# A change to a kernel

A Trainium2 kernel in raw Bass. Each change is traced through the code before it is run; then its result is given, and at the end why.

## The inputs

From the reference program:

~~~python
D_MODEL = 2048
BATCH = 1
SEQ = 256
DEPTH = 2
CHUNK = 64
Q_BLOCK = 128
FOX_HEAD_DIM = 128
FOX_HEADS = D_MODEL // (2 * FOX_HEAD_DIM)
FOX_WIDTH = FOX_HEADS * FOX_HEAD_DIM
CONV_CHANNELS = D_MODEL - FOX_WIDTH
CONV_WIDTH = 31
IN0_WIDTH = 3 * FOX_WIDTH + FOX_HEADS + 2 * CONV_CHANNELS
GDN_HEAD_DIM = 128
GDN_QK_HEADS = D_MODEL // GDN_HEAD_DIM
GDN_V_HEADS = 2 * GDN_QK_HEADS
GDN_QK_WIDTH = GDN_QK_HEADS * GDN_HEAD_DIM
GDN_V_WIDTH = GDN_V_HEADS * GDN_HEAD_DIM
GDN_QKV_WIDTH = 2 * GDN_QK_WIDTH + GDN_V_WIDTH
SHORT_CONV = 4
IN1_WIDTH = GDN_QKV_WIDTH + GDN_V_WIDTH + 2 * GDN_V_HEADS
D_FF = -(-8 * D_MODEL // (3 * 256)) * 256
N_EVEN = (DEPTH + 1) // 2
N_ODD = DEPTH // 2
NORM_EPS = 1e-6
kernel_name = "hybrid_fox_conformer_gdn_trunk"
~~~

The reference program's inputs, by name, type and shape:

~~~text
x: float32 [1, 256, 2048]
norm_mix0: float32 [1, 2048]
w_in0: float32 [1, 2048, 5128]
fgate_bias0: float32 [1, 8]
conv_w0: float32 [1, 31, 1024]
conv_b0: float32 [1, 1024]
conv_ln_g0: float32 [1, 1024]
conv_ln_b0: float32 [1, 1024]
w_out0: float32 [1, 2048, 2048]
norm_mix1: float32 [1, 2048]
w_in1: float32 [1, 2048, 12352]
short_conv1: float32 [1, 4, 8192]
a_log1: float32 [1, 32]
dt_bias1: float32 [1, 32]
o_norm1: float32 [1, 128]
w_out1: float32 [1, 4096, 2048]
norm_ffn: float32 [2, 2048]
w_gate: float32 [2, 2048, 5632]
w_up: float32 [2, 2048, 5632]
w_down: float32 [2, 5632, 2048]
final_norm: float32 [2048]
~~~

## The kernel

This version passes the check below. Parts that the changes do not touch are left out, as marked.

~~~python
import math
from contextlib import ExitStack
import concourse.bass as bass
from concourse import mybir
F32 = mybir.dt.float32
F32R = mybir.dt.float32r
BF16 = mybir.dt.bfloat16
ALU = mybir.AluOpType
ACT = mybir.ActivationFunctionType
AX = mybir.AxisListType
P = 128
T = 256
TT = T // P
D = 2048
KT = D // P
GW = 512
GM = GW // P
# ... lines 18 to 24 left out
GLU_COL = F_COL + HEADS0
# ... lines 26 to 29 left out
SV = V_HEADS // SETS
BA_COL = 12288
DFF = 5632
G_MIX0, G_MIX1, G_FFN0, G_FFN1, G_FINAL = 0, 16, 32, 48, 64
CB, LG, LB, ON, NVEC = 80, 88, 96, 104, 105
NORM_COL = (G_MIX0, G_FFN0, G_MIX1, G_FFN1, G_FINAL)
class Group:
    def __init__(self, w, col, rhs, kind, kc=4, row=0, step=0, at=0, norm=None, k0=0):
        self.w, self.col, self.rhs, self.kind = w, col, rhs, kind
        self.kc, self.row, self.step, self.at, self.norm, self.k0 = kc, row, step, at, norm, k0
# ... lines 40 to 68 left out
def plan():
# ... lines 70 to 88 left out
    segs = [Segment("glu", 2, [Group("in0", GLU_COL, "x", "glu_val", step=GW, norm=0),
# ... lines 90 to 99 left out
    at = resid = pair = scaled = conv = silu = summed = 0
# ... lines 101 to 109 left out
        s.resid, s.pair = resid, pair
# ... lines 111 to 114 left out
def trunk(nc, x, norm_mix0, w_in0, fgate_bias0, conv_w0, conv_b0, conv_ln_g0, conv_ln_b0, w_out0,
# ... lines 116 to 122 left out
    segs = plan()
# ... lines 124 to 126 left out
    n_groups = sum(s.n * len(s.groups) for s in segs)
    ctx = ExitStack()
    with ctx:
# ... lines 130 to 134 left out
        def sb(name, shape, dt=F32, at=None):
            size = 2 if dt == BF16 else 4
            for s in shape[1:]:
                size *= s
            if at is None:
                at = region((size + 31) // 32 * 32)
            return nc.alloc_sbuf_tensor_at(name, shape, dt, offset=base + at)
# ... lines 142 to 150 left out
        xT = sb("xT", [P, KT, T], at=r_at)
# ... lines 152 to 155 left out
        gt = sb("gt", [P, GM, T], at=ut_at + 4096)
        tmp = sb("tmp", [P, 2, T])
        sq_acc = sb("sq_acc", [P, T])
        sq_one = sb("sq_one", [P, T])
        rms = sb("rms", [P, T])
        rstd = sb("rstd", [P, T])
        ident = sb("ident", [P, P])
        ones = sb("ones", [P, P])
        triu = sb("triu", [P, P])
        mask_fox = sb("mask_fox", [P, P])
        vec = sb("vec", [P, NVEC])
# ... lines 167 to 169 left out
        bias = sb("bias", [P, 72])
        eps = sb("eps", [P, 4])
        small = sb("small", [P, 2, 64])
        rms_c = sb("rms_c", [P, TT])
        rstd_c = sb("rstd_c", [P, TT])
        h1 = h_at + 32768
        qT = sb("qT", [P, HEADS0, T], at=h1)
        kT = sb("kT", [P, HEADS0, T], at=h1 + 8192)
        v_tok = sb("v_tok", [P, HEADS0, TT, P], at=h1 + 16384)
        ncT = sb("ncT", [HEADS0, T], at=h1 + 24576)
        logf = sb("logf", [P, TT, HEADS0], at=h1 + 25600)
        cq = sb("cq", [P, TT, HEADS0], at=h1 + 25664)
        mx = sb("mx", [P, 2, TT], at=h1 + 25728)
        rsum = sb("rsum", [P, 2, TT], at=h1 + 25760)
        rinv = sb("rinv", [P, 2, TT], at=h1 + 25792)
        sp = [sb(f"sp{n}", [P, 64], at=h1 + 28672 + 256 * n) for n in range(8)]
        u_pad = sb("u_pad", [P, CT, CONV_W - 1 + T], at=h_at + 16384)
        u_sq = sb("u_sq", [P, CT, T], at=x_at)
        prod = sb("prod", [P, 2, CT - CONV_DVE, T], at=ut_at)
        conv = sb("conv", [P, CT, T], at=xn_at)
# ... lines 190 to 195 stand in the diff
        wsm_s = sb("wsm_s", [P, KT, P], F32R, at=h1 + 20480)
        qk_in = sb("qk_in", [P, 2, SQ, T], at=h_at)
        ys = sb("ys", [P, SQ, T], at=h_at + 4096)
# ... lines 199 to 225 left out
        ctx.enter_context(nc.sbuf_tensor("arena", [P, top[0] // 4], F32))
        acc = ctx.enter_context(nc.psum_tensor("acc", [P, GM, GW], F32))
        aux = [ctx.enter_context(nc.psum_tensor(f"aux{n}", [P, 512], F32)) for n in range(4)]
        def sem(name):
            return ctx.enter_context(nc.semaphore(name))
        raw_in = [sem(f"raw_in{n}") for n in range(NCH)]
        hi_ready, lo_ready, w_used = sem("hi_ready"), sem("lo_ready"), sem("w_used")
        acc_ready, tmp_ready, acc_free = sem("acc_ready"), sem("tmp_ready"), sem("acc_free")
        const_in, x_in, const_step, const_pe, const_cp = (sem(n) for n in
            ("const_in", "x_in", "const_step", "const_pe", "const_cp"))
        x_trans, x_copied = sem("x_trans"), sem("x_copied")
        resid_added, sq_made, sq_added = sem("resid_added"), sem("sq_made"), sem("sq_added")
        ss_ready, rms_ready, rstd_ready = sem("ss_ready"), sem("rms_ready"), sem("rstd_ready")
        xn_ready, xsh_ready, xs_ready = sem("xn_ready"), sem("xsh_ready"), sem("xs_ready")
        gate_silu, h_prod, h_hi, h_ready = sem("gate_silu"), sem("h_prod"), sem("h_hi"), sem("h_ready")
        wsm_in, wsm_hi, wsm_lo, wsm_mm = [sem(f"wsm_in{n}") for n in range(2)], sem("wsm_hi"), sem("wsm_lo"), sem("wsm_mm")
        sp_dve, sp_act = sem("sp_dve"), sem("sp_act")
        fox_pe0, fox_cp = sem("fox_pe0"), sem("fox_cp")
        glu_sig, glu_made, conv_step = sem("glu_sig"), sem("glu_made"), sem("conv_step")
        conv_start, conv_act, conv_added = sem("conv_start"), sem("conv_act"), sem("conv_added")
        ln_pe, ln_dve, ln_act = sem("ln_pe"), sem("ln_dve"), sem("ln_act")
        fx_scores, fx_turned, fx_out = sem("fx_scores"), sem("fx_turned"), sem("fx_out")
        fx_biased, fx_masked, fx_max, fx_exp = sem("fx_biased"), sem("fx_masked"), sem("fx_max"), sem("fx_exp")
        fx_recip, fx_normed, fx_copied = sem("fx_recip"), sem("fx_normed"), sem("fx_copied")
        fx_hi, fx_lo, ln_hi, ln_lo = sem("fx_hi"), sem("fx_lo"), sem("ln_hi"), sem("ln_lo")
        gg_pe, gg_dve, gg_act = sem("gg_pe"), sem("gg_dve"), sem("gg_act")
        sc_step, conv_silu = sem("sc_step"), sem("conv_silu")
        l2_act, l2_pe, l2_dve = sem("l2_act"), sem("l2_pe"), sem("l2_dve")
        gd_pe = [sem(f"gd_pe{a}") for a in range(SQ)]
        gd_dve = [sem(f"gd_dve{a}") for a in range(SQ)]
        gd_act = [sem(f"gd_act{a}") for a in range(SQ)]
        gd_pool, inv_dve, rms_o = sem("gd_pool"), sem("inv_dve"), sem("rms_o")
        rows_out, rows_in = sem("rows_out"), sem("rows_in")
        ld_out, ld_in, xd_out, xd_in = sem("ld_out"), sem("ld_in"), sem("xd_out"), sem("xd_in")
        pool_mark, act_mark = sem("pool_mark"), sem("act_mark")
# ... lines 261 to 267 stand in the diff
            before = None
            for s in segs:
                last = len(s.groups) - 1
# ... lines 271 to 298 left out
        def resid_no(here):
            return here.s.resid + (here.g.at if here.s.name == "in1_last" else here.i)
# ... lines 301 to 309 left out
        def diag8(t):
            return t[:].rearrange("p (d r) -> p d r", d=4)[:, :, 0:256].rearrange("p d (j c) -> p d j c", c=32)
        def square(t, r, c, n):
# ... lines 313 to 325 stand in the diff
                for c in range(NCH):
                    if not is_first(G):
                        sp_e.wait_ge(lo_ready, 8 * G + 2 * c - 6)
                    r0 = g.row + c * g.kc * P
# ... lines 330 to 339 stand in the diff
            steps = [0]
            def link(ins):
                steps[0] += 1
                ins.then_inc(const_step, 1)
                pool.wait_ge(const_step, steps[0])
# ... lines 345 to 347 left out
            link(pool.memset(ident[:], 0.0))
            select(ident[:], [[-1, P]], 0, 1, fill=1.0, op=ALU.not_equal)
            link(pool.memset(ones[:], 1.0))
            link(pool.memset(triu[:], 1.0))
            select(triu[:], [[1, P]], 0, -1)
            link(pool.memset(mask_fox[:], 0.0))
            select(mask_fox[:], [[-1, P]], 0, 1, fill=NEG)
# ... lines 355 to 370 stand in the diff
            def post(here):
                s, i, g, G = here.s, here.i, here.g, here.G
                if g.kind == "resid":
                    R = resid_no(here)
                    for m in range(GM):
                        pool.wait_ge(acc_free, 4 * G + m + 1)
                        apart(pool)
                        row = resid_row(here, m)
                        nc.gpsimd.tensor_tensor(row, row, ut[:, m], ALU.add).then_inc(resid_added, 1)
                    if g.norm is not None:
                        for m in range(GM):
                            n = 16 * g.norm + 4 * i + m
                            pool.wait_ge(resid_added, 4 * R + m + 1)
                            pool.wait_ge(sq_added, n)
# ... lines 385 to 391 stand in the diff
                    nc.gpsimd.tensor_tensor(u_pad[:, 4 * i:4 * i + 4, CONV_W - 1:], gt[:], ut[:],
                                            ALU.mult).then_inc(glu_made, 1)
                if g.kind == "up":
# ... lines 395 to 397 left out
                    nc.gpsimd.tensor_tensor(ut[:], gt[:], ut[:], ALU.mult).then_inc(h_prod, 1)
# ... lines 399 to 408 left out
            def visit(here, before, kc):
# ... lines 410 to 414 left out
                if here.starts and g.kind == "resid" and g.norm is not None:
                    pool.wait_ge(ss_ready, g.norm)
                    pool.memset(sq_acc[:], 0.0).then_inc(sq_zeroed, 1)
                    pool.wait_ge(sq_zeroed, g.norm)
# ... lines 419 to 447 left out
        def scalar_program(act):
            def split_hi(G, c, kc, h):
                if kc == 1 and h == 1:
                    return
                act.wait_ge(raw_in[c], 16 * G + 16)
                if not (isinstance(G, int) and G == 0 and c < 2):
                    if c == 1:
                        act.wait_ge(acc_ready, 4 * G)
                    else:
                        act.wait_ge(w_used, 3 * G + (c - 1 if c else 0))
                k = slice(0, min(2, kc)) if h == 0 else slice(2, kc)
                nc.scalar.activation(w_hi[:, c % 2, k], raw[:, c, k], ACT.Copy).then_inc(hi_ready, 2 if kc == 1 else 1)
            def sums(G, m):
                act.wait_ge(acc_ready, 4 * G + m + 1)
                if not (is_first(G) and m < 2):
                    act.wait_ge(acc_free, 4 * G + m - 1)
                nc.scalar.activation(tmp[:, m % 2], acc[:, m, T:2 * T], ACT.Copy).then_inc(tmp_ready, 1)
            def values(here, m):
                if m % 2:
# ... lines 467 to 469 left out
                    nc.scalar.activation(v_tok[:, 4 * here.i:4 * here.i + 4, t, :],
                                         acc[:, 2 * t, :].rearrange("p (h c) -> p h c", h=4), ACT.Copy,
                                         scale=rstd_c[:, t:t + 1]).then_inc(acc_free, 2)
            def post(here):
                s, i, g, G = here.s, here.i, here.g, here.G
                if g.kind == "gate":
                    act.wait_ge(scaled, here.scaled + 1)
                    nc.scalar.activation(gt[:], gt[:], ACT.Silu).then_inc(gate_silu, 1)
                if g.kind == "glu_gate":
                    act.wait_ge(scaled, here.scaled + 1)
                    nc.scalar.activation(gt[:], gt[:], ACT.Sigmoid).then_inc(glu_sig, 1)
                if g.kind == "resid" and g.norm in (1, 2, 3):
# ... lines 482 to 484 left out
                    nc.scalar.activation(xs[:, bass.ds(4 * i, 4), 0, :], xn[:, 0], ACT.Copy).then_inc(xsh_ready, 1)
            def og_upper(c0, count, src):
                for c in range(c0, c0 + count):
# ... lines 488 to 490 left out
                    nc.scalar.activation(dst[:, k:k + 4, 0, :], src[:, a:a + 4], ACT.Copy).then_inc(og_hi, 1)
            rows = [(norm_mix0, G_MIX0, 16), (norm_mix1, G_MIX1, 16), (norm_ffn, G_FFN0, 32),
                    (final_norm, G_FINAL, 16), (conv_b0, CB, 8), (conv_ln_g0, LG, 8), (conv_ln_b0, LB, 8),
                    (o_norm1, ON, 1)]
            for src, r, n in rows:
                flat = src if len(src.shape) == 1 else src.rearrange("a b -> (a b)")
                act.dma_start(vrow[r:r + n, 0, :], flat.rearrange("(a b) -> a b", b=P)).then_inc(const_in, 16)
            cw = conv_w0[0].rearrange("w (c p) -> (w c) p", p=P)
            act.dma_start(vrow[0:124, 1, :], cw[0:124]).then_inc(const_in, 16)
            act.dma_start(vrow[0:124, 2, :], cw[124:248]).then_inc(const_in, 16)
            sw = short_conv1[0].rearrange("w (c p) -> (w c) p", p=P)
            act.dma_start(vrow[:, 3, :], sw[0:128]).then_inc(const_in, 16)
            act.dma_start(vrow[:, 4, :], sw[128:256]).then_inc(const_in, 16)
            act.dma_start(brow[:, 0:8], fgate_bias0).then_inc(const_in, 16)
            act.dma_start(brow[:, 8:40], a_log1).then_inc(const_in, 16)
# ... lines 506 to 527 stand in the diff
                if s.name == "qkv" and i == 1 and b == 0:
                    steps[0] = fox_act(act)
                if s.name == "out0b" and here.starts:
# ... lines 531 to 544 left out
                for c in range(NCH):
                    def split(h):
                        if c < NCH - 1:
                            split_hi(G, c + 1, g.kc, h)
                        elif kc:
                            split_hi(G + 1, 0, kc, h)
# ... lines 551 to 554 left out
                    if c == 3 and before is not None and before.g.kind.startswith("gdn"):
                        silu_act(act, before)
                    if s.name == "in1_last" and b == 2 and c == 1:
                        act.wait_ge(og_back, 32)
# ... lines 559 to 565 stand in the diff
                        tick(steps)
                    if s.name == "qkv" and c < NCH - 1:
                        conv_taps_act(act, *ADDS(12 * i + 4 * b + c))
# ... lines 569 to 573 left out
                            conv_taps_act(act, *ADDS(12 * i + 4 * b + c))
                            tick(steps, WOVEN(s, i, c))
                if (s.deltanet and b == len(s.groups) - 1) or (s.name == "out0b" and here.starts):
# ... lines 577 to 588 stand in the diff
                    tick(steps)
                if m is not None:
                    sum_(m)
# ... lines 592 to 618 left out
        def norm_act(act, n):
            act.wait_ge(ss_ready, n + 1)
            nc.scalar.activation(rms[:], aux[0][:, 0:T], ACT.Sqrt, bias=eps[:, 0:1], scale=1.0 / D).then_inc(rms_ready, 1)
            nc.scalar.activation(rms_c[:], aux[0][:, T:T + TT], ACT.Sqrt, bias=eps[:, 0:1], scale=1.0 / D)\
                .then_inc(rms_ready, 1)
# ... lines 624 to 639 left out
        def small_act(act, which, n):
            act.wait_ge(wsm_in[which], 16)
            nc.scalar.activation(wsm_s[:, :, 0:n], wsm[:, :, 0:n], ACT.Copy).then_inc(wsm_hi, 1)
        def softplus_act(act, n):
            act.wait_ge(sp_dve, SPD * n + 3)
            nc.scalar.activation(sp[2][:], sp[1][:], ACT.Exp, scale=-1.0).then_inc(sp_act, 1)
            act.wait_ge(sp_dve, SPD * n + 4)
            nc.scalar.activation(sp[4][:], sp[3][:], ACT.Ln).then_inc(sp_act, 1)
        def fox_gate_act(act):
            act.wait_ge(fox_pe0, 1)
            nc.scalar.activation(ncT[:], aux[1][0:HEADS0, 0:T], ACT.Copy, scale=-math.sqrt(P)).then_inc(fox_cp, 1)
            nc.scalar.activation(cq[:].rearrange("p t h -> p (t h)"), aux[2][:, 0:16], ACT.Copy).then_inc(fox_cp, 1)
        def fox_act(act):
# ... lines 653 to 660 left out
            def turned(n):
                for p in range(2):
                    act.wait_ge(fx_turned, 2 * n + p + 1)
                    nc.scalar.activation(pT[:, p], aux[2 * p + 1][:, 0:384], ACT.Copy).then_inc(fx_copied, 1)
# ... lines 665 to 668 left out
            def ln_high(half):
                cs = slice(4 * half, 4 * half + 4)
                for c in range(4 * half, 4 * half + 4):
                    last = nc.scalar.activation(u_sq[:, c], conv[:, c], ACT.Silu, scale=vec[:, LG + c:LG + c + 1],
                                                bias=vec[:, LB + c:LB + c + 1])
# ... lines 674 to 701 left out
            for t in range(TT):
                last = nc.scalar.activation(rms[:, t * P:(t + 1) * P], aux[2 * t + 1][:, 384:512], ACT.Sqrt,
                                            bias=eps[:, 0:1], scale=1.0 / 1024)
# ... lines 705 to 730 left out
        def gdn_act(act, j):
# ... lines 732 to 735 left out
            for n in range(4):
# ... lines 737 to 739 left out
                nc.scalar.activation(qk_sq[:, n // 2, 2 * (n % 2):2 * (n % 2) + 2, :].rearrange("p a t -> p (a t)"),
                                     aux[n][:], ACT.Ln, bias=eps[:, 1:2] if q else eps[:, 0:1],
                                     scale=float(P) if q else 1.0).then_inc(l2_act, 1)
# ... lines 743 to 746 left out
            for h in range(SV):
# ... lines 748 to 750 left out
                row = bass.ds(SV * j + h, 1)
# ... lines 752 to 755 left out
            for h in range(SV):
# ... lines 757 to 759 left out
                row = bass.ds(SV * j + h, 1)
# ... lines 761 to 804 left out
        def vector_program(dve):
# ... lines 806 to 817 left out
            def room(here, before):
# ... lines 819 to 829 left out
                elif kind == "up":
                    if not (isinstance(i, int) and i + s.pair == 0):
                        dve.wait_ge(h_ready, s.pair + i)
                    dve.wait_ge(resid_added, 4 * s.resid)
                elif kind == "glu_val" and i:
                    dve.wait_ge(glu_made, i)
                elif kind.startswith("gdn"):
                    dve.wait_ge(resid_added, 4 * s.resid)
# ... lines 838 to 844 left out
            def gain_split(n, i):
                for k in range(4):
                    kt = 4 * i + k
# ... lines 848 to 854 left out
            def post(here):
# ... lines 856 to 858 left out
                if g.kind == "resid":
                    if g.norm in (1, 2, 3):
                        dve.wait_ge(resid_added, 4 * resid_no(here) + 4)
                        dve.wait_ge(xs_ready, 4 * g.norm + here.i)
                        gain_split(g.norm, here.i)
                    return
                dve.wait_ge(acc_free, 4 * here.G + 4)
# ... lines 866 to 875 left out
            def conv_step_of(here, q):
# ... lines 877 to 885 left out
                for m in range(2 * (q % 2), 2 * (q % 2) + 2):
# ... lines 887 to 889 left out
                    else:
                        last = nc.vector.scalar_tensor_tensor(gt[:, m, s:T], ut[:, m, 0:T - s], w, gt[:, m, s:T],
                                                              ALU.mult, ALU.add)
                last.then_inc(sc_step, 1)
            def long_conv(s, i, b, c):
                n = 4 * b + c
                if s.name == "glu" and i == 1:
                    conv_taps_dve(dve, *TAPS(n - 8))
                if s.name == "qkv":
                    n += 12 * i
                    conv_taps_dve(dve, *TAPS(n))
                    if n == 0:
                        conv_start_dve(dve)
                    if c < NCH - 1:
# ... lines 904 to 911 stand in the diff
                    kt = 4 * c + k
                    last = nc.vector.tensor_scalar(xn[:, c % 2, k], xT[:, kt], vec[:, G_MIX0 + kt:G_MIX0 + kt + 1], None,
                                                   ALU.mult)
# ... lines 915 to 921 left out
            def visit(here, before, kc):
# ... lines 923 to 936 left out
                for c in range(NCH):
# ... lines 938 to 946 left out
                    if c < NCH - 1 or not on:
                        split(1)
                    if s.name == "in1_last" and b == 2 and c == 1:
# ... lines 950 to 956 stand in the diff
                        tick(steps)
                    if c < NCH - 1:
                        long_conv(s, i, b, c)
# ... lines 960 to 983 left out
                if (s.deltanet and b == len(s.groups) - 1) or (s.name == "out0b" and here.starts):
                    for _ in steps[0]:
# ... lines 986 to 1011 stand in the diff
                                    xs[:, 4 * c:4 * c + 4, 0, :].bitcast(F32), ALU.subtract).then_inc(xs_ready, 1)
        def norm_dve(dve, n):
            dve.wait_ge(rms_ready, 2 * n + 2)
            nc.vector.reciprocal(rstd[:], rms[:]).then_inc(rstd_ready, 1)
            nc.vector.reciprocal(rstd_c[:], rms_c[:]).then_inc(rstd_ready, 1)
            dve.wait_ge(rstd_ready, 2 * n + 2)
        def narrow_dve(dve, here, c):
            n = here.G - here.s.first
            if here.s.name == "glu":
# ... lines 1021 to 1042 left out
        def fox_gate_dve(dve):
# ... lines 1044 to 1048 left out
            def link(ins):
                steps[0] += 1
                ins.then_inc(sp_dve, 1)
                dve.wait_ge(sp_dve, steps[0])
# ... lines 1053 to 1058 left out
            nc.vector.tensor_tensor(s0, ps[:, :, 0], s0, ALU.add).then_inc(fg_tmp, 1)
            dve.wait_ge(fg_tmp, 1)
            nc.vector.tensor_tensor(s0, s0, rstd_c[:].unsqueeze(2).to_broadcast([P, TT, HEADS0]), ALU.mult).then_inc(fg_tmp, 1)
            dve.wait_ge(fg_tmp, 2)
            nc.vector.tensor_tensor(s0, s0, fb, ALU.add).then_inc(fg_tmp, 1)
# ... lines 1064 to 1080 left out
        def gates_dve1(dve):
            z, az, e, u, ln, d, m, r = (t[:] for t in sp)
            ps = aux[3][:, 0:256].rearrange("p (t two n) -> p t two n", t=TT, two=2)
            nc.vector.tensor_tensor(small[:], ps[:, :, 0], small[:], ALU.add).then_inc(fg_tmp, 1)
# ... lines 1085 to 1089 left out
            def link(ins):
                steps[0] += 1
                ins.then_inc(sp_dve, 1)
                dve.wait_ge(sp_dve, steps[0])
# ... lines 1094 to 1127 left out
        def conv_taps_act(act, lo, hi):
            if lo == 0 and hi:
                act.wait_ge(glu_made, 2)
            for k in range(lo + 1, hi + 1):
                if k > 2:
                    act.wait_ge(conv_added, k - 2)
                for m in range(CT - CONV_DVE):
                    ct = CONV_DVE + m
                    last = nc.scalar.activation(prod[:, k % 2, m], u_pad[:, ct, k:k + T], ACT.Copy,
                                                scale=conv_w[:, k, ct:ct + 1])
# ... lines 1138 to 1232 left out
        def gdn_dve(dve, j):
# ... lines 1234 to 1239 left out
            for a in range(SQ):
# ... lines 1241 to 1243 left out
                for b in range(2):
                    h = 2 * a + b
                    row = bass.ds(SV * j + h, 1)
# ... lines 1247 to 1317 left out
        def invert(dve, j):
            done = [0]
            def link(ins):
                done[0] += 1
                ins.then_inc(inv_dve, 1)
# ... lines 1323 to 1343 left out
            def cols(m):
# ... lines 1345 to 1410 left out
        def gdn_pool(pool, j):
# ... lines 1412 to 1442 left out
            for half in range(2):
                pool.dma_start(Lb[64 * half:64 * half + 64, 0:1024], l_diag).then_inc(ld_in, 16)
# ... lines 1445 to 1462 left out
        def fox_pool(pool):
            for h in range(HEADS0):
                pool.wait_ge(fx_biased, h + 1)
                w = sc[:, h % 2].rearrange("p t (x c) -> p (t x) c", c=P)[:, 0:4:3, :]
                pool.affine_select(out=w, in_=w, compare_op=ALU.is_ge, fill=NEG, base=0,
# ... lines 1468 to 1475 stand in the diff
            tr(aux[2][:, 0:128], vrow[:, 3, :], ident[:]).then_inc(const_pe, 1)
# ... lines 1477 to 1490 stand in the diff
                for t in range(TT):
                    last = mm(aux[0][:, T + t:T + t + 1], sq_acc[:, t * P:(t + 1) * P], ones[:, 0:1], start=True, stop=True)
                last.then_inc(ss_ready, 1)
            def narrow(which, n):
                pe.wait_ge(wsm_lo, which + 1)
                for t in range(TT):
                    o = aux[3][:, 2 * n * t:2 * n * (t + 1)]
                    for k in range(KT):
                        fr = slice(t * P, (t + 1) * P)
                        mm(o, xs[:, k, 0, fr], wsm_s[:, k, 0:2 * n], start=k == 0, stop=k == KT - 1,
                           skip_group_check=True)
                        last = mm(o[:, 0:n], xs[:, k, 1, fr], wsm_s[:, k, 0:n], start=False, stop=k == KT - 1,
                                  skip_group_check=True)
                last.then_inc(wsm_mm, 1)
            pe.wait_ge(const_step, N_CONST)
            pe.wait_ge(const_cp, 4)
            steps = [iter(())]
            def values(here, c):
                G = here.G
                for low, tokens in V_QUARTER if c < NCH - 1 else V_LAST:
# ... lines 1511 to 1513 left out
                    for t, k, h in ((t, k, h) for t in tokens for k in range(4) for h in range(1 if low else 2)):
                        kk = 4 * c + k
                        if kk == 0 and h == 0 and not low:
                            pe.wait_ge(acc_free, 4 * G + 2 * t - 3)
# ... lines 1518 to 1524 left out
            def visit(here, before, kc_):
# ... lines 1526 to 1534 left out
                for c in range(NCH):
                    pe.wait_ge(hi_ready, 8 * G + 2 * c + 2)
                    if s.name in NORMED and here.starts:
                        pe.wait_ge(xs_ready, 4 * g.norm + c + 1)
# ... lines 1539 to 1553 left out
                    for low, rows in QUARTER if c < NCH - 1 else LAST_QUARTER:
                        if low:
                            pe.wait_ge(lo_ready, 8 * G + 2 * c + 2)
                        for n, (m, k) in enumerate((m, k) for m in rows for k in range(g.kc)):
                            if c == 0 and not low and k == 0:
                                if is_first(G):
                                    pe.wait_ge(x_copied, KT)
                                else:
                                    pe.wait_ge(acc_free, 4 * G + m - 3)
                            kk = g.kc * c + k
                            end = kk == NCH * g.kc - 1
                            cols = slice(m * P, (m + 1) * P)
                            if low:
                                last = mm(acc[:, m, T:2 * T], w_lo[:, c % 2, k, cols], r[:, kk, 0], start=False,
# ... lines 1568 to 1570 left out
                                elif c < NCH - 1 and (m, k) == (GM - 1, g.kc - 1):
                                    last.then_inc(w_used, 1)
                            else:
                                mm(acc[:, m, :], w_hi[:, c % 2, k, cols], r[:, kk], start=kk == 0, stop=end,
# ... lines 1575 to 1581 stand in the diff
                n = G - s.first
                if s.name == "glu" and n == 0:
                    narrow(0, HEADS0)
                if s.name == "glu" and n == 1:
                    pe.wait_ge(fox_lf, 1)
                    for t in range(TT):
                        o = aux[2][:, 8 * t:8 * t + 8]
                        for q in range(t + 1):
                            w = triu if q == t else ones
# ... lines 1591 to 1599 left out
                if s.name == "in1_first" and n == 1:
# ... lines 1601 to 1603 left out
                    mm(aux[2][:, 0:V_HEADS], ones[:], gate_g[:, 0], start=True, stop=True).then_inc(gg_pe, 1)
                    for t in range(TT):
                        mm(aux[3][0:V_HEADS, t * P:(t + 1) * P], gate_g[:, t], triu[:], start=True, stop=True)
                    mm(aux[3][0:V_HEADS, 2 * P:2 * P + 1], gate_g[:, 0], ones[:, 0:1], start=True, stop=True)\
                        .then_inc(gg_pe, 1)
                if s.deltanet and b == len(s.groups) - 1:
# ... lines 1610 to 1624 stand in the diff
        def fox_pe(pe, mm, tr):
            clock, qkv = [0], seg_of["qkv"][0]
            def scores(n):
                pe.wait_ge(scaled, qkv.scaled + (2 if n < 2 else 4))
                pe.wait_ge(fox_cp, 2)
                for p in range(2):
                    h = 2 * n + p
                    sel = ident[0:HEADS0, h:h + 1].to_broadcast([HEADS0, P])
# ... lines 1633 to 1647 left out
            def outputs(n):
                pe.wait_ge(acc_free, 4 * (qkv.first + (3 if n < 2 else 6)))
# ... lines 1650 to 1688 left out
        def gdn_pe(pe, mm, tr, j):
            clock = [0]
            def fr(t):
# ... lines 1692 to 1815 left out
NORMED = ("glu", "gu0", "in1_first")
# ... lines 1817 to 1834 left out
N_CONST_PE = 3
# ... lines 1836 to 1868 left out
~~~

## The check

Each version is built for the chip and then run in the instruction-level simulator with its race detector on. The run must end, and the outputs must be finite and agree with the reference within bounds. A version can fail by a data race, a semaphore race, a deadlock, NaN or inf, wrong values, a read of memory that it has not written, or a refusal by the build. The simulator fills memory that was never written with NaN and refuses most reads of bytes that still belong to an earlier tile.

## Change 1, to the kernel above

~~~diff
--- before.py
+++ after.py
@@ -190,6 +190,8 @@
         sc = sb("sc", [P, 2, 2, T])
         pT = sb("pT", [P, 2, 384], at=h1 + 28672)
         stage = sb("stage", [P, TT, D], at=h1)
+        sq_all = sb("sq_all", [P, KT * T], at=h1)
+        xg = sb("xg", [P, KT, T], at=h1 + 16384)
         vrow = sb("vrow", [P, 5, P], at=h_at)
         brow = sb("brow", [1, 72], at=h_at + 4096)
         wsm = sb("wsm", [P, KT, 64], at=h1 + 16384)
@@ -261,7 +263,10 @@
         fg_tmp, fox_lf = sem("fg_tmp"), sem("fox_lf")
         og_saved, og_back, scaled = sem("og_saved"), sem("og_back"), sem("scaled")
         og_hi, og_ready, sq_zeroed = sem("og_hi"), sem("og_ready"), sem("sq_zeroed")
-        y_made, y_pe, y_out, out_sent = sem("y_made"), sem("y_pe"), sem("y_out"), sem("out_sent")
+        y_pe, y_out, out_sent = sem("y_pe"), [sem(f"y_out{t}") for t in range(TT)], sem("out_sent")
+        x_half, sq_tiles, sq_tree = sem("x_half"), sem("sq_tiles"), sem("sq_tree")
+        xg_made, xg_last, y_sq, y_ss, y_rms, y_rstd = (sem(n) for n in
+            ("xg_made", "xg_last", "y_sq", "y_ss", "y_rms", "y_rstd"))
         def rhs_of(g):
             return {"x": xs, "h0": hs[0], "h1": hs[1]}[g.rhs][:, g.k0:]
         def walk(eng, visit, peel_first=True):
@@ -313,13 +318,19 @@
             return t[:, 0:1024].rearrange("p (j c) -> p j c", c=32)[:, r:r + n, c:c + n]
         def tiles(t, a):
             return t[:, 2 * a:2 * a + 2].rearrange("p b t c -> p (b t) c")
+        def y_bank(g, t):
+            return aux[2 * g + t][:] if g < 2 else acc[:, 2 * g - 4 + t, :]
+        def NORM_AT(s):
+            return 2 if s.name == "glu" else 1
         def tick(steps, n=1):
             for _ in range(n):
                 next(steps[0], None)
         def is_first(G):
             return isinstance(G, int) and G == 0
         def sync_program(sp_e):
-            sp_e.dma_start(stage[:], x.rearrange("o (t p) d -> p (o t) d", p=P)).then_inc(x_in, 16)
+            for half, landed in enumerate((x_half, x_in)):
+                cols = slice(half * D // 2, (half + 1) * D // 2)
+                sp_e.dma_start(stage[:, :, cols], x[0, :, cols].rearrange("(t p) d -> p t d", p=P)).then_inc(landed, 16)
             def load(here, before, kc):
                 g, G = here.g, here.G
                 w = weights[g.w]
@@ -330,10 +341,10 @@
                     col = bass.ds(g.col + g.step * here.i, GW)
                     sp_e.dma_start(raw[:, c, 0:g.kc], w[r0:r0 + g.kc * P, col].rearrange("(k p) n -> p k n", p=P))\
                         .then_inc(raw_in[c], 16)
-            sp_e.wait_ge(const_in, 16 * 15)
+            sp_e.wait_ge(x_half, 16)
             walk(sp_e, load, peel_first=False)
             for t in range(TT):
-                sp_e.wait_ge(y_out, 15 + t)
+                sp_e.wait_ge(y_out[t], 4)
                 sp_e.dma_start(out[0, t * P:(t + 1) * P, :], stage[:, t]).then_inc(out_sent, 16)
             sp_e.wait_ge(out_sent, 16 * TT)
         def pool_program(pool):
@@ -355,16 +366,7 @@
             for n, v in enumerate((EPS, P * EPS)):
                 link(pool.memset(eps[:, n:n + 1], v))
             assert steps[0] == N_CONST, steps[0]
-            pool.wait_ge(const_pe, 6)
             link(pool.memset(u_pad[:, :, 0:CONV_W - 1], 0.0))
-            link(pool.memset(sq_acc[:], 0.0))
-            for k in range(KT):
-                pool.wait_ge(x_copied, k + 1)
-                if k:
-                    pool.wait_ge(sq_added, k)
-                nc.gpsimd.tensor_tensor(sq_one[:], xT[:, k], xT[:, k], ALU.mult).then_inc(sq_made, 1)
-                pool.wait_ge(sq_made, k + 1)
-                nc.gpsimd.tensor_tensor(sq_acc[:], sq_acc[:], sq_one[:], ALU.add).then_inc(sq_added, 1)
             def resid_row(here, m):
                 t0 = 4 * (here.g.at if here.s.name == "in1_last" else here.i)
                 return xT[:, bass.ds(t0 + m, 1), :].rearrange("p a t -> p (a t)")
@@ -385,7 +387,7 @@
                             apart(pool)
                             row = resid_row(here, m)
                             nc.gpsimd.tensor_tensor(sq_one[:], row, row, ALU.mult).then_inc(sq_made, 1)
-                            pool.wait_ge(sq_made, n + 1)
+                            pool.wait_ge(sq_made, n - 15)
                             nc.gpsimd.tensor_tensor(sq_acc[:], sq_acc[:], sq_one[:], ALU.add).then_inc(sq_added, 1)
                 if g.kind == "glu_gate":
                     pool.wait_ge(glu_sig, i + 1)
@@ -506,22 +508,27 @@
             act.dma_start(brow[:, 40:72], dt_bias1).then_inc(const_in, 16)
             act.dma_start(wsm[:, :, 0:HEADS0], w_in0[0, :, F_COL:F_COL + HEADS0]
                            .rearrange("(k p) n -> p k n", p=P)).then_inc(wsm_in[0], 16)
+            def x_copy(k):
+                act.wait_ge(x_trans, k // 2 + 1)
+                for h in range(2):
+                    nc.scalar.activation(xT[:, k + h], acc[:, (k // 2) % 4, h * T:(h + 1) * T], ACT.Copy)\
+                        .then_inc(x_copied, 1)
+            for k in range(0, 8, 2):
+                x_copy(k)
             act.wait_ge(const_pe, 6)
             nc.scalar.activation(vec[:], aux[0][:, 0:NVEC], ACT.Copy).then_inc(const_cp, 1)
             nc.scalar.activation(conv_w[:].rearrange("p w c -> p (w c)"), aux[1][:, 0:248], ACT.Copy).then_inc(const_cp, 1)
             nc.scalar.activation(short_w[:].rearrange("p w c -> p (w c)"), aux[2][:, 0:256], ACT.Copy).then_inc(const_cp, 1)
             nc.scalar.activation(bias[:], aux[3][:, 0:72], ACT.Copy).then_inc(const_cp, 1)
-            for k in range(0, KT, 2):
-                act.wait_ge(x_trans, k // 2 + 1)
-                for h in range(2):
-                    nc.scalar.activation(xT[:, k + h], acc[:, (k // 2) % 4, h * T:(h + 1) * T], ACT.Copy)\
-                        .then_inc(x_copied, 1)
+            for k in range(8, KT, 2):
+                x_copy(k)
             act.wait_ge(const_step, N_CONST)
             for c in range(4):
                 act.wait_ge(xn_ready, c + 1)
                 nc.scalar.activation(xs[:, 4 * c:4 * c + 4, 0, :], xn[:, c % 2], ACT.Copy).then_inc(xsh_ready, 1)
-            split_hi(0, 0, 4, 0)
-            split_hi(0, 0, 4, 1)
+                if c == 1:
+                    split_hi(0, 0, 4, 0)
+                    split_hi(0, 0, 4, 1)
             steps = [iter(())]
             def visit(here, before, kc):
                 s, i, b, g, G = here.s, here.i, here.b, here.g, here.G
@@ -559,7 +566,17 @@
                         og_upper(2, 2, qk_old)
                     if c == 0 and before is not None:
                         post(before)
-                    if here.starts and c == 1 and g.norm is not None and g.kind != "resid" and s.name in NORMED:
+                    if s.name == "glu" and here.starts and c == 0:
+                        for half in range(2):
+                            nc.scalar.activation(sq_all[:, half * 2048:(half + 1) * 2048],
+                                                 xT[:, 8 * half:8 * half + 8].rearrange("p k t -> p (k t)"), ACT.Square)\
+                                .then_inc(sq_tiles, 1)
+                    if s is segs[-1] and isinstance(i, int) and i == s.n - 1 and c:
+                        act.wait_ge(resid_added, 4 * (s.resid + c))
+                        for k in range(4 * c - 4, 4 * c):
+                            last = nc.scalar.activation(xg[:, k], xT[:, k], ACT.Copy, scale=vec[:, G_FINAL + k:G_FINAL + k + 1])
+                        last.then_inc(xg_made, 1)
+                    if here.starts and c == NORM_AT(s) and g.norm is not None and g.kind != "resid" and s.name in NORMED:
                         norm_act(act, g.norm)
                     narrow_act(act, here, c)
                     if WOVEN(s, i, c):
@@ -577,12 +594,13 @@
                     for _ in steps[0]:
                         pass
             walk(act, visit)
-            norm_act(act, 4)
-            for k in range(KT // 2):
-                act.wait_ge(y_pe, k + 1)
-                for t in range(TT):
-                    nc.scalar.activation(stage[:, t, k * T:(k + 1) * T], aux[(2 * k + t) % 4][:, 0:T], ACT.Copy)\
-                        .then_inc(y_out, 1)
+            act.wait_ge(y_ss, 1)
+            nc.scalar.activation(rms_c[:], acc[:, 3, 0:TT], ACT.Sqrt, bias=eps[:, 0:1], scale=1.0 / D).then_inc(y_rms, 1)
+            act.wait_ge(y_rstd, 1)
+            for g in range(4):
+                act.wait_ge(y_pe, 2 * g + 1)
+                nc.scalar.activation(stage[:, 0, g * GW:(g + 1) * GW], y_bank(g, 0), ACT.Copy, scale=rstd_c[:, 0:1])\
+                    .then_inc(y_out[0], 1)
         def in_turn(steps, on, sum_, split):
             for n, m in enumerate((0, None, 1, None, 2, 3)):
                 if on and n in (0, 1, 3, 4):
@@ -904,8 +922,8 @@
                         conv_adds_dve(dve, *ADDS(n))
             dve.wait_ge(const_step, N_CONST)
             dve.wait_ge(const_cp, 4)
-            dve.wait_ge(x_copied, KT)
             for c in range(4):
+                dve.wait_ge(x_copied, 4 * c + 4)
                 if c >= 2:
                     dve.wait_ge(xs_ready, c - 1)
                 for k in range(4):
@@ -950,7 +968,15 @@
                         og_lower(2, 2, qk_old)
                     if c == 0 and before is not None:
                         post(before)
-                    if here.starts and c == 1 and s.name in NORMED:
+                    if s.name == "glu" and here.starts and c == 0:
+                        dve.wait_ge(sq_tiles, 2)
+                        for n in (2048, 1024, 512):
+                            dve.wait_ge(sq_tree, (2048, 1024, 512).index(n))
+                            nc.vector.tensor_tensor(sq_all[:, 0:n], sq_all[:, 0:n], sq_all[:, n:2 * n], ALU.add)\
+                                .then_inc(sq_tree, 1)
+                        dve.wait_ge(sq_tree, 3)
+                        nc.vector.tensor_tensor(sq_acc[:], sq_all[:, 0:T], sq_all[:, T:2 * T], ALU.add).then_inc(sq_added, KT)
+                    if here.starts and c == NORM_AT(s) and s.name in NORMED:
                         norm_dve(dve, g.norm)
                     narrow_dve(dve, here, c)
                     if WOVEN(s, i, c):
@@ -986,26 +1012,24 @@
                         pass
             here = walk(dve, visit)
             R, i = resid_no(here), here.i
-            dve.wait_ge(sq_added, 16 * 4 + 4 * i)
             for m in range(GM):
                 row = xT[:, 4 * i + m]
                 dve.wait_ge(acc_free, 4 * here.G + m + 1)
                 nc.vector.tensor_tensor(row, row, ut[:, m], ALU.add).then_inc(resid_added, 1)
+            dve.wait_ge(resid_added, 4 * R + 4)
+            last_rows = xT[:, 4 * i:4 * i + 4]
+            nc.vector.tensor_tensor(gt[:], last_rows, last_rows, ALU.mult).then_inc(y_sq, 1)
             for m in range(GM):
-                row, n = xT[:, 4 * i + m], 16 * 4 + 4 * i + m
-                one = tmp[:, m % 2]
-                dve.wait_ge(resid_added, 4 * R + m + 1)
-                nc.vector.tensor_tensor(one, row, row, ALU.mult).then_inc(sq_made, 1)
-                dve.wait_ge(sq_made, n + 1)
-                dve.wait_ge(sq_added, n)
-                nc.vector.tensor_tensor(sq_acc[:], sq_acc[:], one, ALU.add).then_inc(sq_added, 1)
-            norm_dve(dve, 4)
-            for c in range(4):
-                for k in range(4):
-                    kt = 4 * c + k
-                    last = nc.vector.scalar_tensor_tensor(xT[:, kt], xT[:, kt], vec[:, G_FINAL + kt:G_FINAL + kt + 1],
-                                                          rstd[:], ALU.mult, ALU.mult)
-                last.then_inc(y_made, 1)
+                k = 4 * i + m
+                last = nc.vector.tensor_scalar(xg[:, k], xT[:, k], vec[:, G_FINAL + k:G_FINAL + k + 1], None, ALU.mult)
+            last.then_inc(xg_last, 1)
+            dve.wait_ge(y_rms, 1)
+            nc.vector.reciprocal(rstd_c[:], rms_c[:]).then_inc(y_rstd, 1)
+            dve.wait_ge(y_rstd, 1)
+            for g in range(4):
+                dve.wait_ge(y_pe, 2 * g + 2)
+                nc.vector.tensor_scalar(stage[:, 1, g * GW:(g + 1) * GW], y_bank(g, 1), rstd_c[:, 1:2], None, ALU.mult)\
+                    .then_inc(y_out[1], 1)
         def first_lower(dve, c):
             dve.wait_ge(xsh_ready, c + 1)
             nc.vector.tensor_tensor(xs[:, 4 * c:4 * c + 4, 1, :], xn[:, c % 2],
@@ -1468,8 +1492,19 @@
                                    pattern=[[0, TT], [-1, P]], channel_multiplier=1).then_inc(fx_masked, 1)
         def tensor_program(pe):
             mm, tr = nc.tensor.matmul, nc.tensor.transpose
+            def x_turn(k):
+                if k >= 8:
+                    pe.wait_ge(x_copied, k - 6)
+                for h in range(2):
+                    for t in range(TT):
+                        last = tr(acc[:, (k // 2) % 4, h * T + t * P:h * T + (t + 1) * P],
+                                  stage[:, t, (k + h) * P:(k + h + 1) * P], ident[:])
+                last.then_inc(x_trans, 1)
+            pe.wait_ge(const_step, N_CONST_PE)
+            pe.wait_ge(x_half, 16)
+            for k in range(0, 8, 2):
+                x_turn(k)
             pe.wait_ge(const_in, 16 * 15)
-            pe.wait_ge(const_step, N_CONST_PE)
             tr(aux[0][:, 0:NVEC], vrow[0:NVEC, 0, :], ident[0:NVEC, 0:NVEC]).then_inc(const_pe, 1)
             tr(aux[1][:, 0:124], vrow[0:124, 1, :], ident[0:124, 0:124]).then_inc(const_pe, 1)
             tr(aux[1][:, 124:248], vrow[0:124, 2, :], ident[0:124, 0:124]).then_inc(const_pe, 1)
@@ -1477,14 +1512,8 @@
             tr(aux[2][:, 128:256], vrow[:, 4, :], ident[:]).then_inc(const_pe, 1)
             mm(aux[3][:, 0:72], ones[0:1, :], brow[:], start=True, stop=True).then_inc(const_pe, 1)
             pe.wait_ge(x_in, 16)
-            for k in range(0, KT, 2):
-                if k >= 8:
-                    pe.wait_ge(x_copied, k - 6)
-                for h in range(2):
-                    for t in range(TT):
-                        last = tr(acc[:, (k // 2) % 4, h * T + t * P:h * T + (t + 1) * P],
-                                  stage[:, t, (k + h) * P:(k + h + 1) * P], ident[:])
-                last.then_inc(x_trans, 1)
+            for k in range(8, KT, 2):
+                x_turn(k)
             def norm(n):
                 pe.wait_ge(sq_added, 16 * n + 16)
                 mm(aux[0][:, 0:T], ones[:], sq_acc[:], start=True, stop=True)
@@ -1575,7 +1604,7 @@
                                    skip_group_check=True)
                             if s.deltanet and n % 8 in ((7,) if low else (3, 7)):
                                 tick(steps)
-                    if s.name in NORMED and here.starts and c == 1:
+                    if s.name in NORMED and here.starts and c == NORM_AT(s):
                         norm(g.norm)
                     if s.name == "qkv" and WOVEN(s, i, c):
                         tick(steps)
@@ -1610,15 +1639,28 @@
                     for _ in steps[0]:
                         pass
             walk(pe, visit)
-            norm(4)
-            for k in range(KT // 2):
-                pe.wait_ge(y_made, k // 2 + 1)
-                if k >= 2:
-                    pe.wait_ge(y_out, 2 * k - 2)
+            def y_turn(g):
                 for t in range(TT):
-                    for h in range(2):
-                        last = tr(aux[(2 * k + t) % 4][:, h * P:(h + 1) * P], xT[:, 2 * k + h, t * P:(t + 1) * P], ident[:])
-                last.then_inc(y_pe, 1)
+                    if (g, t) == (3, 1):
+                        pe.wait_ge(y_rms, 1)
+                    for q in range(4):
+                        last = tr(y_bank(g, t)[:, q * P:(q + 1) * P], xg[:, 4 * g + q, t * P:(t + 1) * P], ident[:])
+                    last.then_inc(y_pe, 1)
+            for g in range(3):
+                pe.wait_ge(xg_made, g + 1)
+                if g == 2:
+                    pe.wait_ge(acc_free, 4 * n_groups)
+                y_turn(g)
+            pe.wait_ge(sq_added, 16 * 4 + 12)
+            pe.wait_ge(y_sq, 1)
+            for t in range(TT):
+                fr = slice(t * P, (t + 1) * P)
+                mm(acc[:, 3, t:t + 1], sq_acc[:, fr], ones[:, 0:1], start=True, stop=False)
+                for m in range(GM):
+                    last = mm(acc[:, 3, t:t + 1], gt[:, m, fr], ones[:, 0:1], start=False, stop=m == GM - 1)
+            last.then_inc(y_ss, 1)
+            pe.wait_ge(xg_last, 1)
+            y_turn(3)
         def DOWN_NEEDS(s, g):
             layer_pairs = 0 if s.resid < 16 else 11
             return layer_pairs + min(11, 4 * (g.at + 1))
~~~

### Trace

1. The hunks, in order.
- Buffers: `sq_all` [P, 4096] fp32 at `h1` (bytes 0 to 16383), `xg` [P, 16, 256] at `h1 + 16384` (16384 to 32767).
- Semaphores: `y_out` becomes a list; `x_half`, `sq_tiles`, `sq_tree`, `xg_made`, `xg_last`, `y_sq`, `y_ss`, `y_rms`, `y_rstd` are new.
- Helpers: `y_bank`, `NORM_AT` (2 for glu).
- Sync: `x` loads in two column halves; weight loads wait on `x_half`; stores wait on `y_out[t]` >= 4.
- Pool: the `const_pe` wait before the `u_pad` memset, the `sq_acc` memset and the first square loop go; the `sq_made` wait becomes `n - 15`.
- ScalarE: `x_copy` split around the constant copies; `split_hi` moved to `c == 1`; squares into `sq_all`; `xg` chunks 0 to 2; new tail.
- VectorE: `x_copied` wait per chunk; add tree into `sq_acc`; new tail.
- TensorE: `x_turn` split; norm at `NORM_AT`; new tail.

2. Who shares bytes with `u_pad`? It is `[P, CT, CONV_W - 1 + T]` at `h_at + 16384`. With 1024 conv channels CT is 8, so 8 × 286 × 4 = 9152 bytes: `h_at + 16384` to `h_at + 25535`. `vrow` covers `h_at` to `h_at + 2559`; `brow` covers `h_at + 4096` to `h_at + 4383`; `stage` and `wsm` start at `h1 = h_at + 32768` or later. None overlaps, so the removed `const_pe` wait guarded no printed alias. The memset is linked through `const_step`, and the gate product follows it on Pool after that link's own wait. The position of `raw` is left out.

3. Split load. `stage` is 2 × 2048 × 4 = 16384 bytes at `h1`. `x_turn(k)` for k = 0, 2, 4, 6 reads columns up to (6+1+1) × 128 = 1024, behind `x_half` >= 16. k = 8 to 14 stand behind `x_in` >= 16. Each semaphore has one DMA, so 16 means landed. k = 8 reuses acc bank 0 after `x_copied` >= 2, k = 14 bank 3 after >= 8, the counts of k = 0 and k = 6. The constant transposes write `aux`, separate banks from the `acc` that ScalarE reads then. No cycle: ScalarE's first four `x_copy` calls need only `x_half` and `const_step` work, and `const_pe` needs only `const_in`.

4. Early `split_hi(0, 0, 4, h)`. It waits `raw_in[0]` >= 16, which needs only the sync queue past `x_half`. ScalarE then resumes at `xn_ready` >= 3; VectorE's c = 2 needs `xs_ready` >= 1, from `xsh_ready` 1, already sent. The addresses of `raw` and `w_hi` are left out. Sync no longer waits on `const_in`; an alias with `vrow` would have been unguarded against its TensorE reads before as well, since the old wait covered only the landing, and no printed tensor shows one.

5. `sq_all` over `stage`. TensorE's last reads of `stage` end at `x_trans` 8, which ScalarE waited on in `x_copy(14)`. The overwrite is ordered. The Square reads `xT`, written by ScalarE itself. Is there a wait on `x_copied`? Not directly, but ScalarE waited `xn_ready` >= 4, and VectorE raises that after `dve.wait_ge(x_copied, 16)` at c = 3. Completion of all 16 copies reaches ScalarE through that chain.

6. The tree. After `sq_tiles` >= 2: n = 2048 waits `sq_tree` >= 0, n = 1024 waits >= 1, n = 512 waits >= 2; the final add waits >= 3 and sums [0:256] and [256:512]. Every fold is a multiple of 256, so tokens align. `sq_acc` is fully written and `sq_added` jumps 0 to 16, matching `norm(0)`'s wait of 16. No printed wait names a value between 1 and 15: Pool's start at n = 16. `wsm` at 16384 and `wsm_s` at 20480 lie past `sq_all`. `qT` and `kT` overlap it but belong to qkv, whose results follow `rstd`, hence the tree.

7. Norm at c = 2 for glu. All three engines use `NORM_AT`. Does a user of `rstd_c` run before? `narrow(0, ...)` on TensorE comes after the c loop, and on VectorE `norm_dve` precedes `narrow_dve` in the same c. The bodies of `narrow_dve` are left out; the gate work depends on `wsm_mm`, which comes only after the first group.

8. `sq_made` count. The first 16 increments are gone. At n = 16 the count after the multiply is 1 = 16 − 15; at n = 76, 61 + ... the last Pool trip is n = 64 + 8 + 3 = 75, count 60 = 75 − 15. The figure 76 above is the `sq_added` total after it, which equals TensorE's `16 * 4 + 12`. The first resid norm zeroes `sq_acc` after `ss_ready` >= 1, with `sq_zeroed` >= 1. That Pool skips the post of the last group follows from VectorE doing it in its tail.

9. `xg` on ScalarE. In the last trip (i = 3), c = 1, 2, 3 wait `resid_added` >= 4(resid + c) and read rows 0–3, 4–7, 8–11. Pool raises these from `acc_free` of groups G−3 to G−1; group G−1 drains by ScalarE's own `sums`, issued in the previous visit or early in this one, and VectorE's add of `tmp` behind them; their placement is partly left out. Does `xg` overlap a matmul operand still in use? It sits at `h_at + 49152` to `h_at + 65535`. The last segment reads an `hs` buffer, whose address is left out. `stage` at `h_at + 32768` and the mixer tensors start at `h1`, which suggests two 32 KiB halves; the down step for 5632 = 44 tiles does not fit one 32 KiB half in hi/lo form (16 tiles × 2 KiB). Which half the final four groups read cannot be formed. If it is the `h1` half, this write races TensorE. The matter stays open. Whether `isinstance(i, int)` holds on the last trip also rests on `walk`; VectorE's tail uses `xT[:, 4 * i + m]` plainly, which points to an integer.

10. TensorE tail. g = 0, 1 write `aux[0..3]` after `xg_made` >= g + 1. g = 2 writes acc banks 0, 1 after `acc_free` >= 4·n_groups. The sum matmuls write bank 3, columns 0 and 1; t = 1's `start=True` clears written-bits only after t = 0's group has ended, so data stays. ScalarE reads bank 3 after `y_ss`. (3,0) writes bank 2; (3,1) writes bank 3 only after `y_rms`. `y_pe` runs 1 to 8; ScalarE takes 2g+1 (t = 0), VectorE 2g+2 (t = 1), always different banks.

11. VectorE tail. The last rows of `xT` are squared into `gt` after `resid_added` >= 4R+4; `ut` reads are complete by then. `rstd_c` is guarded by `y_rms` and `y_rstd` on both engines. Writes to `stage` follow `y_ss`, after all main matmuls, and do not touch `xg`. Values: x·gain transposed, times per-token rstd on partitions, over 12 + 4 tiles. `y_out[t]` reaches 4.

12. Weighing. No printed line gives a certain fault. The riskiest accesses are the ScalarE write of `xg` during the last group, ordered by `resid_added` for its source but open on the unseen `hs` address, and the Square of `xT`, closed by the `xn_ready` chain to `x_copied` 16. A data race on `xg` is the possible failure; on the printed lines the version is expected to pass.

Verdict before the run: it passes the check (chance of passing: 62 in 100).

### Result

The version passed the check. It also gave the right result on a Trainium2 chip.

## Why change 1 passed

A near version deadlocked:

~~~text
DeadlockException: Deadlock detected!
simulate(): machine quiescent with 6 timeline(s) still parked — deadlock:
  Core 0: PL waits for an instruction of its own.
  The program has branches, so an instruction said to be still to come may never run.
  Core 0: PL is stuck at I-1463 (TensorTensor, kernel.py:391): sq_made (Sem118) is 1 and must be >= 17. PL I-1459 (TensorTensor, kernel.py:389) adds 1 on each pass of its loop, and PL is stuck in that loop at I-1463; 35 more instructions would add to it.
[cut]
~~~

From that version to this one:

~~~diff
--- before.py
+++ after.py
@@ -388,5 +388,5 @@
                             row = resid_row(here, m)
                             nc.gpsimd.tensor_tensor(sq_one[:], row, row, ALU.mult).then_inc(sq_made, 1)
-                            pool.wait_ge(sq_made, n + 1)
+                            pool.wait_ge(sq_made, n - 15)
                             nc.gpsimd.tensor_tensor(sq_acc[:], sq_acc[:], sq_one[:], ALU.add).then_inc(sq_added, 1)
                 if g.kind == "glu_gate":
~~~

The change removes Pool's opening loop over `range(KT)`, which raised both `sq_added` and `sq_made` 16 times. `sq_added` keeps its 16 through the last add of VectorE's tree, `.then_inc(sq_added, KT)`, so `n = 16 * g.norm + 4 * i + m` still fits `pool.wait_ge(sq_added, n)` and TensorE's `16 * n + 16`. Nothing replaces the 16 increments of `sq_made`: the Pool multiply in `post` is now its only printed source.

The rule comes from the code: a wait must name the count that the remaining increments give. At the first Pool trip, n = 16, the multiply takes `sq_made` to 1, and `pool.wait_ge(sq_made, n - 15)` asks for 1. At n = 75 both are 60. The add into `sq_acc` thus waits for exactly its own multiply into `sq_one`.

The near version kept `n + 1`, which the removed loop made right in the original kernel. Its message matches: "sq_made (Sem118) is 1 and must be >= 17", with Pool parked at I-1463 after one pass of I-1459. Every later increment lies behind that wait in Pool's own stream. The Trainium skill page "Debugging Trainium Hangs" names unsatisfiable semaphore waits as a cause of hangs; no run of the near version on a chip is shown.

The trace in hindsight. Step 8 decided it: 1 = 16 − 15 at n = 16, and 60 = 75 − 15 at the last Pool trip. Step 6 closed the `sq_added` side.

Step 3 is false in "`const_pe` needs only `const_in`": on TensorE the constant transposes also stand behind `pe.wait_ge(const_step, N_CONST_PE)`, `pe.wait_ge(x_half, 16)` and the first four `x_turn` calls. None of these waits on ScalarE, so the finding of no cycle holds. The fragment "at n = 76, 61 + ..." in step 8 names a Pool trip that does not exist, and the step corrects it to n = 75.

Steps 4 (`raw`, `w_hi`), 7 (`narrow_dve`), 8 (Pool skipping the last post) and 9 (`hs`, `walk`) rested on left-out lines. The simulated run settles step 9: no race on `xg` was reported, and `xg_made` reached 3, so `i` is an integer on the last trip.

To carry over. When a change removes or moves a loop that increments semaphores, list each semaphore it raised and recount every later wait that uses a cumulative value, at the first and last trip. One semaphore may be compensated by a larger increment while its neighbour needs a new offset.
